# A change to a kernel

A Trainium2 kernel in raw Bass. Each change is traced through the code before it is run; then its result is given, and at the end why.

## The inputs

From the reference program:

~~~python
D_MODEL = 1024
BATCH = 1
SEQ = 1024
DEPTH = 1
DEC_BATCH = 1
DEC_SEQ = 256
PAST_LEN = 128
GRID_W = 64
D_MIX = D_MODEL
NA_HEADS = 8
NA_HEAD_DIM = D_MIX // 2 // NA_HEADS
NA_KH = 8
NA_KW = 16
DIFF_HEADS = 4
DIFF_HALF_DIM = D_MIX // 2 // DIFF_HEADS // 2
DIFF_V_DIM = 2 * DIFF_HALF_DIM
W_NA = NA_HEADS * NA_HEAD_DIM
W_DIFF = DIFF_HEADS * DIFF_V_DIM
D_IN = 3 * W_NA + 3 * W_DIFF
Q_BLOCK = 128
T5_BUCKETS = 32
T5_MAX_DIST = 128
N_EXPERTS = 16
CAPACITY_FACTOR = 2
D_EXPERT = 2816
EPS = 1e-6
kernel_name = 'hymba_na_diff_ec_encoder'
_drawn_inputs = setup_inputs
def setup_inputs(seed: int = 0) -> dict:
    key = jax.random.key(seed)
    ks = jax.random.split(key, 20)
    f32 = jnp.float32
    nrm = lambda k, shape, s: (jax.random.normal(k, shape, f32) * s)
    return {
        'x_prompt': nrm(ks[0], (BATCH, SEQ, D_MODEL), 1.0),
        'x_sample': nrm(ks[1], (DEC_BATCH, DEC_SEQ, D_MODEL), 1.0),
        'mix_norm_w': 1.0 + nrm(ks[2], (DEPTH, D_MODEL), 0.02),
        'w_in': nrm(ks[3], (DEPTH, D_MODEL, D_IN), D_MODEL ** -0.5),
        'na_rpb': nrm(ks[4], (DEPTH, NA_HEADS, 2 * NA_KH - 1, 2 * NA_KW - 1), 0.2),
        'na_norm_w': 1.0 + nrm(ks[5], (DEPTH, NA_HEAD_DIM), 0.02),
        't5_table': nrm(ks[6], (T5_BUCKETS, DIFF_HEADS), 0.2),
        'lambda_q1': nrm(ks[7], (DEPTH, DIFF_HALF_DIM), 0.1),
        'lambda_k1': nrm(ks[8], (DEPTH, DIFF_HALF_DIM), 0.1),
        'lambda_q2': nrm(ks[9], (DEPTH, DIFF_HALF_DIM), 0.1),
        'lambda_k2': nrm(ks[10], (DEPTH, DIFF_HALF_DIM), 0.1),
        'subln_w': 1.0 + nrm(ks[11], (DEPTH, DIFF_V_DIM), 0.02),
        'w_out': nrm(ks[12], (DEPTH, D_MIX, D_MODEL), D_MIX ** -0.5),
        'ffn_norm_w': 1.0 + nrm(ks[13], (DEPTH, D_MODEL), 0.02),
        'w_router': nrm(ks[14], (DEPTH, D_MODEL, N_EXPERTS), D_MODEL ** -0.5),
        'w_gate': nrm(ks[15], (DEPTH, N_EXPERTS, D_MODEL, D_EXPERT), D_MODEL ** -0.5),
        'w_up': nrm(ks[16], (DEPTH, N_EXPERTS, D_MODEL, D_EXPERT), D_MODEL ** -0.5),
        'w_down': nrm(ks[17], (DEPTH, N_EXPERTS, D_EXPERT, D_MODEL), D_EXPERT ** -0.5),
        'final_norm_w': 1.0 + nrm(ks[18], (D_MODEL,), 0.02),
    }
def setup_inputs(seed=0):
    import zlib
    import numpy as np
    out = dict(_drawn_inputs(seed))
    spreads = {}
    factors = {'na_norm_w': 3.61,
     'lambda_k1': 189.248,
     'lambda_q2': 6.619,
     'lambda_k2': 8.0,
     'subln_w': 5.106,
     'ffn_norm_w': 4.322,
     'final_norm_w': 24.401,
     'lambda_q1': 64.0}
    for name, (base, spread) in spreads.items():
        noise = np.random.default_rng([zlib.crc32(name.encode()), seed]).standard_normal(out[name].shape)
        drawn = base * np.exp(spread * noise) if base else spread * noise
        out[name] = __import__('jax').numpy.asarray(drawn.astype(out[name].dtype))
    for name, factor in factors.items():
        out[name] = (out[name] * factor).astype(out[name].dtype)
    return out
~~~

## The kernel

This version passes the check below. Parts that the changes do not touch are left out, as marked.

~~~python
import math
import numpy as np
import concourse.bass as bass
from concourse import mybir
from concourse.alu_op_type import AluOpType as ALU
F32 = mybir.dt.float32
F32R = mybir.dt.float32r
BF16 = mybir.dt.bfloat16
U32 = mybir.dt.uint32
ACT = mybir.ActivationFunctionType
AX_X = mybir.AxisListType.X
P = 128
D = 1024
KT = D // P
NPR, NSA = 1024, 256
T = NPR + NSA
TT = T // P
TPR = NPR // P
# ... lines 19 to 22 left out
JOBS = 4
NE, FF = 16, 2816
FT = FF // P
CP, CS = 2 * NPR // NE, 2 * NSA // NE
CT = CP + CS
EPS = 1e-6
SCALE = 0.125
# ... lines 30 to 33 left out
NAS = JOBS * TT
STEPS = JOBS8 * TT
CHUNKS = 6
WO_STEP = (3, 6, 8)
LAST = STEPS - TT
GR = NPR // GW
OC = 8
def na_window(t):
    if t >= TPR:
        return TPR, NSA
# ... lines 44 to 47 left out
def row_start(r):
    return min(max(r - NA_KH // 2, 0), GR - NA_KH)
def df_keys(t):
    return (0, NPR) if t < TPR else (NPR, NSA)
def step_blocks(s):
# ... lines 53 to 66 stand in the diff
def fill_end(s):
# ... lines 68 to 73 stand in the diff
UNIT_COLS = []
for _n, _c in ([((j, i), qk_cols(j, i)) for j in range(JOBS + 1) for i in (1, 0)]
               + [(("v", b), 2560 + b * P) for b in (0, 3, 1, 2)]
               + [((j, i), qk_cols(j, i)) for j in range(JOBS + 1, JOBS8) for i in (1, 0)]):
    UNIT[_n] = len(UNIT_COLS)
# ... lines 79 to 101 left out
FIN_GROUPS = ((7,), (8,), (9,), (0, 1), (2,), (3, 4), (5, 6))
# ... lines 103 to 106 left out
PARTS = 5
# ... lines 108 to 130 left out
def build(nc, x_prompt, x_sample, mix_norm_w, w_in, na_rpb, na_norm_w, t5_table, lambda_q1,
# ... lines 132 to 156 left out
    K = 1024
    BASE = (nc.sbuf_base + 63) // 64 * 64
    top = [0]
    def at(name, shape, dt, off):
        size = int(np.prod(shape[1:])) * (2 if dt == BF16 else 4)
        top[0] = max(top[0], off + size)
        return nc.alloc_sbuf_tensor_at(name, list(shape), dt, offset=BASE + off)
# ... lines 164 to 170 left out
    Kh = [at(f"K{b}_h", [P, T], F32R, (80 + 20 * b) * K) for b in range(2)]
    Kl = [at(f"K{b}_l", [P, T], F32R, (85 + 20 * b) * K) for b in range(2)]
    Qh = at("Qh", [P, T], F32R, 90 * K)
    Ql = at("Ql", [P, T], F32R, 95 * K)
    V = at("V", [P, TT, 512], F32, 110 * K)
# ... lines 176 to 189 left out
    TS = [at(f"TS{b}", [P, 2, 6, GW], F32, (155 + 8 * b) * K) for b in range(2)]
    TR = [at(f"TR{b}", [P, 2, GR, 3 * OC], F32, (166 + 3 * b) * K) for b in range(2)]
    BS = [at(f"BS{b}", [P, NSA + P], F32, 162 * K + 1536 * b) for b in range(2)]
    BT = [at("BT0", [P, 1920], F32, 166 * K), at("BT1", [P, 1920], F32, 150 * K)]
    E0 = 173 * K + 512
# ... lines 195 to 202 stand in the diff
    t5_x = at("t5_x", [DF_H * OC, 2 * NPR + GW], F32, E0 + 21 * K)
    t5_w = at("t5_w", [DF_H * OC, 2 * TPR - 1, 2 * GR - 1, OC], F32, E0)
    rpb_s = at("rpb_s", [P, P], F32, E0 + 16 * K)
    rpb_p = at("rpb_p", [P, P], F32, E0 + 16 * K + 512)
    lam_v = at("lam_v", [P, 4, NA_D], F32, E0 + 17 * K)
    lam_t = at("lam_t", [P, 4, NA_D], F32, E0 + 18 * K)
    t5_s = at("t5_s", [DF_H, 32], F32, E0 + 19 * K)
    t5_p = at("t5_p", [DF_H, 2 * NPR], F32, 80 * K)
    msk_c = at("msk_c", [P, P], F32, E0 + 19 * K + 512)
    msk_j = at("msk_j", [P, P], F32, E0 + 20 * K + 512)
    msk_w = at("msk_w", [P, 8, GW], F32, E0 + 29 * K)
    S0 = E0 + 31 * K
# ... lines 215 to 307 left out
    S = nc.alloc_psum_tensor("S", [P, 2, 1024], F32)
    PT = nc.alloc_psum_tensor("PT", [P, 2, 512], F32)
    OG = nc.alloc_psum_tensor("OG", [P, 2, 512], F32)
    O, G = OG[:, 0, :], OG[:, 1, :]
# ... lines 312 to 342 left out
    fill_ready, fill_hi, fill_split = sem("fill_ready"), sem("fill_hi"), sem("fill_split")
    scores_ready, scores_read = sem("scores_ready"), sem("scores_read")
# ... lines 345 to 350 left out
    out_ready, out_read = sem("out_ready"), sem("out_read")
# ... lines 352 to 402 left out
            return load_dst(n)[:, a % 8:a % 8 + b, :]
        return load_dst(n)[:, :, a:a + 256]
    def piece_conv(buf, g):
        w, _, a, b = PIECES[g % NPC]
# ... lines 407 to 412 stand in the diff
        @block.sync
        def _(sp):
            def va_piece(w):
                sp.dma_start(va_st[w][:, :, :], win[:, 1024 + 256 * w:1280 + 256 * w].rearrange("(k p) f -> p k f", p=P)
# ... lines 417 to 463 left out
            def df_sample_table(h):
                sp.dma_start(BS[h % 2][:, :], Fs_d[h, :, P - 1:P - 1 + NSA + P]).then_inc(bs_in[h % 2], 16)
# ... lines 466 to 470 left out
            sp.wait_ge(scores_read, 2 * TT)
            na_table(2)
            unit((3, 1), (3, 0))
            sp.wait_ge(scores_read, 4 * TT)
            na_table(3)
            unit((4, 1), (4, 0), ("v", 0), ("v", 3))
            sp.wait_ge(table_ready, JOBS)
# ... lines 478 to 487 left out
            sp.wait_ge(scores_read, 2 * (NAS + TT))
# ... lines 489 to 491 left out
            sp.wait_ge(scores_read, 2 * (NAS + 2 * TT))
# ... lines 493 to 514 left out
            sp.wait_ge(fill_ready, CHUNKS * JOBS8)
# ... lines 516 to 521 left out
            sp.wait_ge(out_ready, STEPS)
# ... lines 523 to 557 left out
        def _(pe):
            def turn(f, blocks):
                if f >= 2:
                    pe.wait_ge(turned_copied, f - 1)
                for m, src in enumerate(blocks):
                    mm = pe.transpose(PT[0:src.shape[1], f % 2, m * P:(m + 1) * P], src, identf[:, :])
                mm.then_inc(turned, 1)
# ... lines 565 to 567 left out
            def crosses(out, lhs_b, lhs_l, rhs_b, rhs_l, ks):
                for k in ks:
                    pe.matmul(out, lhs_b(k), rhs_l(k), start=False, stop=False)
                    mm = pe.matmul(out, lhs_l(k), rhs_b(k), start=False, stop=(k == KT - 1))
                return mm
            def v_tile(n, hi, mid, lo, t, split=None):
                if n >= 4:
                    pe.wait_ge(v_copied, n - 3)
                if n == V_B:
                    pe.wait_ge(scores_read, 2 * NAS)
                tok = slice(t * P, (t + 1) * P)
                out = S[:, n // 2 % 2, n % 2 * 512:n % 2 * 512 + 256]
# ... lines 580 to 582 left out
                mm = crosses(out, lambda k: hT_b[:, k, tok], lambda k: hT_l[:, k, tok], mid, lo, range(KT))
                mm.then_inc(v_ready, 1)
            def of_tile(w):
                return lambda k: w[:, k, :]
            def outer(w):
                return lambda k: w[:, :, k, :]
            def project(j, c, k0, k1):
                i, t0, ln = CHUNK[c]
# ... lines 591 to 600 stand in the diff
                if k1 == KT:
                    mm.then_inc(fill_ready, 1)
            def project_part(s, part):
                j, (c, k0, k1) = s // TT + 1, SHARE[s % TT]
# ... lines 605 to 620 stand in the diff
                q = slice(t * P, (t + 1) * P)
                for at_, key, ln in chunks:
                    kk = slice(k0 + key, k0 + key + ln)
                    for n, (a, b) in enumerate(((Qh, Kh), (Qh, Kl), (Ql, Kh))):
                        for hf in range(2):
                            rows = slice(64 * hf, 64 * hf + 64)
                            mm = pe.matmul(S[:, hf, at_:at_ + ln], a[rows, q], b[j % 2][rows, kk],
                                           start=(n == 0), stop=(n == 2))
                mm.then_inc(scores_ready, 1)
            def exp_blocks(s):
                t = s % TT
                if s >= NAS:
                    sums = E[:, 2 * (s % 2), :] if s < LAST else A
                    return [sums[:, b * P:(b + 1) * P] for b in range(df_keys(t)[1] // P)]
                nk = na_window(t)[1]
                return [En[:, 2 * (s % 2) + hf, b * P:(b + 1) * P] for hf in range(2) for b in range(nk // P)]
            def turn_exps(s, fills):
                blocks = exp_blocks(s)
                if 0 in fills:
                    if s < NAS:
                        pe.wait_ge(exp_done, 2 * (s + 1))
                    else:
                        pe.wait_ge(mixed, s - NAS + 1)
                for n in fills:
                    if blocks[4 * n:4 * n + 4]:
                        turn(F_TURN[s] + n, blocks[4 * n:4 * n + 4])
            def values(s):
# ... lines 648 to 662 stand in the diff
                        mm = pe.matmul(O[:, 0:P], PTs[:, b, :], V[:, k0 // P + b, cols],
                                       start=(b == 0), stop=(b == nk // P - 1))
# ... lines 665 to 671 stand in the diff
                for c in range(2):
                    turn(2 * t + c, [xin[t % 4][:, b * P:(b + 1) * P] for b in range(4 * c, 4 * c + 4)])
            x_tile_turn(0)
            for t in range(TT):
                if t + 1 < TT:
                    x_tile_turn(t + 1)
                if t == 0:
                    pe.wait_ge(va_rounded, 1)
                pe.wait_ge(turned_copied, 2 * (t + 1))
                v_tile(V_A + t, of_tile(va_h[0]), of_tile(va_b[0]), of_tile(va_l[0]), t, split=1 if t == 0 else None)
            pe.wait_ge(va_split, 2)
            for t in range(TT):
# ... lines 684 to 707 stand in the diff
            pe.wait_ge(w_split, 2 * UNIT["v", 2] + 2)
            for t in range(TT):
                v_tile(V_B + TT + t, of_tile(w2_h), of_tile(w2_b), of_tile(w2_l), t)
            for s in range(NAS, LAST):
                scores(s)
                if s - 2 >= NAS:
                    values(s - 2)
                project_part(s, 0)
                if s - 1 >= NAS:
                    turn_exps(s - 1, (0, 1))
                project_part(s, 1)
            for s in range(LAST, STEPS):
                scores(s)
                if s <= LAST + 1:
                    values(s - 2)
                if s == LAST:
                    turn_exps(s - 1, (0, 1))
# ... lines 725 to 736 left out
            def wo_half(t, c):
                if c == 0:
                    if t == 0:
                        pe.wait_ge(scores_read, 2 * STEPS)
# ... lines 741 to 744 left out
                for ks in ([(2 * m, 2 * m + 1) for m in range(KT // 2)] if t == 0 and c == 0 else [range(KT)]):
# ... lines 746 to 750 left out
                    for k in ks:
                        mm = pe.matmul(S[:, t % 2, cols], yT_b[:, t % 2, k, :], wo_l[:, k, cols],
                                       start=False, stop=(k == KT - 1))
                if c == 1:
                    mm.then_inc(mixed_ready, 1)
            def router(t):
                pe.wait_ge(turned_copied, wo_fill["h", t] + 2)
                if t == 0:
                    pe.wait_ge(wrt_in, 32)
                    pe.wait_ge(out_read, STEPS)
                else:
                    pe.wait_ge(logits_neg, t)
                for k in range(KT):
                    mm = pe.matmul(G[:, 0:NE], h2T[:, k, :], wrt[:, k, :],
                                   start=(k == 0), stop=(k == KT - 1))
                mm.then_inc(logits_ready, 1)
            def aff_turn(t):
# ... lines 768 to 770 left out
                pe.transpose(O[0:NE, 256:256 + P], aff[:, t, :], identf[:, :]).then_inc(aff_ps, 1)
# ... lines 772 to 789 left out
            pe.transpose(S[:, 0, 0:48], least[:, :], identf[0:48, 0:48]).then_inc(cutoff_ps, 1)
# ... lines 791 to 803 left out
            for t in range(TPR, TT):
# ... lines 805 to 807 left out
                mm = count(ranks[:, 1, TPR:TT, :], one,
                           chosen[:, 0, t, :].unsqueeze(1).to_broadcast([P, TT - TPR, NE]), last=t == TT - 1)
            mm.then_inc(pos_ps, 1)
            def index_list(n):
# ... lines 812 to 817 left out
                for t in range(2):
                    mm = pe.matmul(PT[:, 0, 8:8 + PARTS], ohs[:, t, :],
                                   NG[:, TPR + t, job(n - 1), 0:PARTS].rearrange("p a b -> p (a b)"),
                                   start=(t == 0), stop=(t == 1))
                mm.then_inc(idx_ps, 1)
            def x_turn(q, b):
                for m in range(2):
                    d = 2 * q + m
                    mm = pe.transpose(x_banks[b][:, m * CP:(m + 1) * CP], xe[:, d * P:(d + 1) * P], identf[:, :])
                if q % 2 == 0:
                    mm = pe.transpose(x_banks[b][:, 2 * CP:2 * CP + 4 * CS], xsm[:, q // 2, :], identf[:, :])
                mm.then_inc(xturned, 1)
            def y_turn(e, q):
                for m in range(2):
                    mm = pe.transpose(PT[:, q % 2, m * P:(m + 1) * P], yTe[:, (2 * q + m) % 4, :], identf[:, :])
                if e == NE - 1:
                    for m in range(2):
                        mm = pe.transpose(PT[0:CS, q % 2, 256 + m * P:256 + (m + 1) * P],
                                          yTs[:, (2 * q + m) % 4, :], identf[:, :])
                elif q % 2:
                    mm = pe.transpose(PT[:, 1, 2 * CP:2 * CP + 4 * CS], yTs[:, :, :].rearrange("p c n -> p (c n)"),
                                      identf[:, :])
                mm.then_inc(yturned, 1)
# ... lines 841 to 850 left out
            def gate_and_up(e, k0):
# ... lines 852 to 861 left out
                for k in (k0, k0 + 1):
                    pe.wait_ge(split, e * NPC + k + 1)
                    wlk, out = piece_conv(wl, e * NPC + k), gu_slot(e, k)
                    for m in range(2):
                        for kt in range(KT):
                            mm = low(out[:, m, :], wlk[:, kt, m * P:(m + 1) * P], Xb[:, kt, :], kt == KT - 1)
                    mm.then_inc(pieces_done, 1)
            def down_highs(e, ks, cs, last):
                half_ = (ks[0] - GU) // HALF
                for k in ks:
# ... lines 872 to 876 left out
                    for c in cs:
# ... lines 878 to 887 left out
                        for f in range(nf):
                            mm = pe.matmul(down_bank(e, d), whk[:, f, c * P:(c + 1) * P], hx[:, f0 + f, :],
                                           start=(f0 + f == 0), stop=(last and f0 + f == FT - 1), skip_group_check=True)
                return mm
            def down_lows(e, ks, cs, last):
                half_ = (ks[0] - GU) // HALF
                for k in ks:
# ... lines 895 to 899 left out
                    for c in cs:
                        for f in range(nf):
                            mm = low(down_bank(e, 4 * half_ + c), wlk[:, f, c * P:(c + 1) * P], hb[:, f0 + f, :],
                                     last and f0 + f == FT - 1)
                    if cs[-1] == 3 and last:
                        mm.then_inc(pieces_done, 1)
            def down(e, ks, cs, lows_first=False):
                if lows_first:
                    down_lows(e, ks, cs, False)
                    mm = down_highs(e, ks, cs, True)
                    if cs[-1] == 3:
                        mm.then_inc(pieces_done, len(ks))
# ... lines 912 to 963 left out
        def _(act):
            def va_round(w):
                act.wait_ge(va_in[w], 16)
                act.activation(va_h[w][:, :, :], va_st[w][:, :, :], ACT.Copy).then_inc(va_rounded, 1)
            def w_round(n, parts=(0, 1)):
                u = UNIT[n]
                act.wait_ge(w_in, 16 * (u + 1))
                if n[0] == "v":
                    if n[1] == 0:
                        act.wait_ge(fill_ready, CHUNKS * JOBS + 3)
                    elif n[1] == 3:
                        act.wait_ge(fill_ready, CHUNKS * (JOBS + 1))
                    else:
                        act.wait_ge(scores_read, 2 * 3 * TT)
                    b = n[1]
                    dst = w2_h[:, :, (b - 1) * P:b * P] if b in (1, 2) else w_h[1 if b == 0 else 0][:, :, :]
                else:
                    j, i = n
                    if j == JOBS + 1:
                        act.wait_ge(v_ready, V_B + TT)
                    elif j:
                        act.wait_ge(fill_ready, CHUNKS * (j - 1) + (3 if i else 6))
                    else:
                        act.wait_ge(v_ready, TT)
                    dst = w_h[i][:, :, :]
                for m in parts:
                    k = slice(m * KT // 2, (m + 1) * KT // 2)
                    act.activation(dst[:, k, :], w_st[:, k, :], ACT.Copy).then_inc(w_rounded, 1)
            def wo_round(m):
                act.wait_ge(wo_in[m % 3], 16 * (m // 3 + 1))
                act.activation(wo_h[:, 2 * m:2 * m + 2, :], wo_st[m % 3][:, :, :], ACT.Copy).then_inc(wo_rounded, 1)
            def h_round(t):
                for c in range(2):
                    f = F_X + 2 * t + c
                    act.wait_ge(turned, f + 1)
                    act.activation(hT_b[:, 4 * c:4 * c + 4, t * P:(t + 1) * P],
                                   PT[:, f % 2, :].rearrange("p (k n) -> p k n", k=4), ACT.Copy)
                    act.activation(hT_h[:, 4 * c:4 * c + 4, t * P:(t + 1) * P],
                                   PT[:, f % 2, :].rearrange("p (k n) -> p k n", k=4),
                                   ACT.Copy).then_inc(turned_hi, 1)
# ... lines 1004 to 1017 left out
            w_round((0, 1))
            w_round((0, 0))
            act.wait_ge(lam_sums, 2)
            act.activation(lam_s[:, 2:4], lam_s[:, 0:2], ACT.Exp).then_inc(lam_exp, 1)
            act.wait_ge(F_out, 16)
# ... lines 1023 to 1029 stand in the diff
                if c == 3:
                    w_round((1, 1))
            def step_project(s):
                j, (c, _, k1) = s // TT + 1, SHARE[s % TT]
                if j < JOBS8 and k1 == KT:
                    proj_round(j, c)
            def exps(s, hf):
                j, t, col = s // TT, s % TT, 2 * (s % TT) + hf
                e = En[:, 2 * (s % 2) + hf, 0:na_window(t)[1]] if s < NAS else E[:, 2 * (s % 2) + hf, 0:df_keys(t)[1]]
                if col == 0 and j >= 2:
                    act.wait_ge(y_stored, 16 * (j - 1))
                act.wait_ge(scores_read, 2 * s + hf + 1)
# ... lines 1042 to 1058 stand in the diff
                for hf in range(2):
                    act.activation(junk[0][:, 64 * hf:64 * hf + 64], PT[:, f % 2, 64 * hf:64 * hf + 64],
                                   ACT.Square, accum_out=sso[j % 2][:, t, hf:hf + 1])
                act.activation(o_all[j % 2][:, t, :], PT[:, f % 2, 0:P], ACT.Copy).then_inc(turned_copied, 1)
            def df_out(s):
                j, t = s // TT, s % TT
# ... lines 1065 to 1090 stand in the diff
            w_round((JOBS + 1, 1))
            for s in range(NAS, LAST):
                j, t = s // TT, s % TT
                exps(s, 0)
                if s - 2 >= NAS:
                    df_out(s - 2)
                exps(s, 1)
                if s - 1 >= NAS:
                    turned_copy(s - 1)
                step_project(s)
                if t in (1, 2) and j + 1 < JOBS8:
                    w_round((j + 1, 0), (t - 1,))
                if t in (6, 7) and j + 2 < JOBS8:
                    w_round((j + 2, 1), (t - 6,))
            for s in range(LAST, STEPS):
                exps(s, 0)
# ... lines 1107 to 1121 left out
            def y_round(t):
                for c in range(2):
# ... lines 1124 to 1127 left out
                    act.activation(yT_h[:, t % 2, 4 * c:4 * c + 4, :],
                                   PT[:, f % 2, :].rearrange("p (k n) -> p k n", k=4),
                                   ACT.Copy).then_inc(turned_hi, 1)
# ... lines 1131 to 1133 left out
            for t in range(TT + 2):
# ... lines 1135 to 1147 left out
                if t == TT:
                    act.wait_ge(logits_ready, TT - 1)
                    for c in range(2):
                        f = wo_fill["h", TT - 1] + c
                        act.wait_ge(turned, f + 1)
                        act.activation(h2T[:, 4 * c:4 * c + 4, :], PT[:, f % 2, :].rearrange("p (k n) -> p k n", k=4),
                                       ACT.Copy).then_inc(turned_copied, 1)
            def x_round(n, q, b):
# ... lines 1156 to 1159 left out
                act.activation(X[:, 2 * q:2 * q + 2, 0:CP],
                               x_banks[b][:, 0:2 * CP].rearrange("p (k n) -> p k n", k=2),
                               ACT.Copy).then_inc(x_hi, 1)
            def p_round(g):
# ... lines 1164 to 1167 left out
                act.activation(piece_conv(wh, g), piece_stage(g), ACT.Copy).then_inc(rounded, 1)
# ... lines 1169 to 1184 left out
            def low_copies(e, j):
                if j < GU:
                    act.activation((glo, ulo)[j % 2][:, :, :], gu_slot(e, j)[:, :, CT:2 * CT],
                                   ACT.Copy).then_inc(lows_copied, 1)
                elif j in (GU + HALF - 1, NPC - 1):
                    for c in (0, 2):
                        act.activation(ylo[:, c:c + 2, :], down_banks(e, 4 * (j == NPC - 1) + c)[:, :, CT:2 * CT],
                                       ACT.Copy).then_inc(lows_copied, 2)
# ... lines 1193 to 1197 left out
            for e in range(NE):
                for k in range(NPC):
# ... lines 1200 to 1205 left out
                    if 1 <= k <= GU:
# ... lines 1207 to 1210 left out
                        else:
                            act.wait_ge(hidden_made, n)
                            act.activation(hx[:, j - 1:j + 1, 0:CT], hh[:, :, :], ACT.Copy).then_inc(hidden_hi, 1)
# ... lines 1214 to 1239 left out
            act.activation(xe[:, :], xw[:, :], ACT.Copy, scale=rsx[:, TT:TT + 1]).then_inc(rows_done, 1)
        @block.vector
        def _(dve):
            own = Own(dve, dve_own)
            def t5_table_rows():
                for a, z, b in t5_runs():
                    dve.tensor_copy(t5_p[:, a:z], t5_s[:, b:b + 1].to_broadcast([DF_H, z - a]))
                dve.memset(t5_p[:, 2 * NPR - 1:2 * NPR], 0.0).then_inc(t5_ready, 1)
# ... lines 1248 to 1259 left out
            def w_lows(n, parts=(0, 1)):
                if n[0] == "v" and n[1] in (1, 2):
                    cols = slice((n[1] - 1) * P, n[1] * P)
                    hi, mid, lo = w2_h[:, :, cols], w2_b[:, :, cols], w2_l[:, :, cols]
                else:
                    i = (1 if n[1] == 0 else 0) if n[0] == "v" else n[1]
                    hi, mid, lo = w_h[i][:, :, :], w_b[i][:, :, :], w_l[i][:, :, :]
                for m in parts:
                    k = slice(m * KT // 2, (m + 1) * KT // 2)
                    dve.wait_ge(w_rounded, 2 * UNIT[n] + m + 1)
                    dve.tensor_copy(mid[:, k, :], w_st[:, k, :])
                    dve.tensor_tensor(lo[:, k, :], w_st[:, k, :], hi[:, k, :].bitcast(F32),
                                      ALU.subtract).then_inc(w_split, 1)
# ... lines 1273 to 1306 left out
            def v_copy(n, t, c0, cols):
                dve.wait_ge(v_ready, n + 1)
                dve.tensor_copy(V[:, t, c0:c0 + cols],
                                S[:, n // 2 % 2, n % 2 * 512:n % 2 * 512 + cols]).then_inc(v_copied, 1)
# ... lines 1311 to 1332 left out
            for t in range(TT):
                v_copy(V_A + TT + t, t, 256, 256)
                if t == 1:
                    w_lows((0, 1))
                if t == 6:
                    w_lows((0, 0))
# ... lines 1339 to 1342 left out
            dve.wait_ge(lam_exp, 1)
            own(dve.tensor_tensor(lam_s[:, 4:5], lam_s[:, 3:4], lam_s[:, 2:3], ALU.subtract))
            own.wait()
            own(dve.tensor_scalar(lam_s[:, 5:6], lam_s[:, 4:5], -LAMBDA_INIT, None, ALU.add))
            def proj_lows(j, c):
# ... lines 1348 to 1354 stand in the diff
                proj_lows(0, c)
                if c == 3:
                    w_lows((1, 1))
            def step_project(s):
                j, (c, _, k1) = s // TT + 1, SHARE[s % TT]
                if j < JOBS8 and k1 == KT:
                    proj_lows(j, c)
            def bias_max(s, hf, src, bias, dst):
                col = 2 * (s % TT) + hf
                dve.tensor_tensor_reduce(dst, src, bias, -1.0, BIG, ALU.add, ALU.min,
                                         nmax[:, col:col + 1]).then_inc(scores_read, 1)
            def na_bias(s):
                j, t = s // TT, s % TT
                nk = na_window(t)[1]
                if t == 0:
                    dve.wait_ge(table_ready, j + 1)
                if s == 0:
                    dve.wait_ge(turned, 2 * TT)
                    dve.wait_ge(squared, TT)
                    dve.wait_ge(W_out, 16 * OC)
# ... lines 1375 to 1399 stand in the diff
                n = V_B + t
                dve.wait_ge(v_ready, n + 1)
                dve.tensor_copy(V[:, t, :].rearrange("p (b c) -> p b c", b=4)[:, 0:4:3, :],
                                S[:, n // 2 % 2, n % 2 * 512:n % 2 * 512 + 256].rearrange("p (b c) -> p b c", b=2)
                                ).then_inc(v_copied, 1)
                if t in (1, 4):
                    w_lows(("v", 1 + t // 4))
            for t in range(TT):
                v_copy(V_B + TT + t, t, P, 256)
                if t == 1:
                    w_lows((JOBS + 1, 1))
            def mix(s):
                j, t = s // TT, s % TT
                nk = df_keys(t)[1]
                a = E[:, 2 * (s % 2), 0:nk]
# ... lines 1415 to 1424 left out
            def df_bias(s):
                j, t = s // TT, s % TT
                nk, tl = df_keys(t)[1], t if t < TPR else t - TPR
# ... lines 1428 to 1432 left out
                if s == NAS:
                    dve.wait_ge(turned_copied, F_OUT[NAS - 1] + 1)
                if s < LAST + 2:
                    dve.wait_ge(turned, fill_end(max(s - 2, NAS - 1)))
                else:
                    dve.wait_ge(mixed, s - 2 - NAS + 1)
                dve.wait_ge(scores_ready, s + 1)
                for c in range(2):
                    if t < TPR:
                        tab = BT[h % 2][:, (TPR - 1 - t) * P:(TPR - 1 - t) * P + nk]
                    else:
                        tab = BS[h % 2][:, (1 - tl) * P:(1 - tl) * P + nk]
# ... lines 1445 to 1475 left out
            def affT_copy(t):
                dve.wait_ge(aff_ps, t + 1)
                row, part = 32 * (t // 2 % 2 if t < TPR else 2), t // 4 if t < TPR else 1
                dve.tensor_copy(WK[row:row + NE, part, t % 2 * P:(t % 2 + 1) * P],
                                O[0:NE, 256:256 + P]).then_inc(affT_ready, 1)
# ... lines 1481 to 1509 left out
            for t in range(TT + 2):
# ... lines 1511 to 1533 left out
                if 1 <= t <= TT:
# ... lines 1535 to 1542 left out
                    for c in range(2 if u < TT - 1 else 0):
# ... lines 1544 to 1547 left out
                        dve.tensor_copy(h2T[:, 4 * c:4 * c + 4, :],
                                        PT[:, f % 2, :].rearrange("p (k n) -> p k n", k=4)).then_inc(turned_copied, 1)
# ... lines 1550 to 1595 left out
            def index_sum(n):
# ... lines 1597 to 1611 left out
                dve.tensor_reduce(gate[:, c, 1:2], PT[:, 0, 10:8 + PARTS], AX_X, ALU.add).then_inc(idx_ready, 1)
# ... lines 1613 to 1634 left out
            def low_sums(e, j):
                if j < GU:
                    n = e * EVICTS + j + 1
                    hi, lo = gu_slot(e, j)[:, :, 0:CT], (glo, ulo)[j % 2][:, :, :]
                    dve.wait_ge(lows_copied, n)
                    if j % 2 == 0:
                        dve.tensor_tensor(gg[:, :, :], hi, lo, ALU.add).then_inc(gate_added, 1)
                    else:
                        dve.tensor_tensor(uu[:, :, :], hi, lo, ALU.add).then_inc(up_added, 1)
# ... lines 1644 to 1718 left out
        def _(pool):
# ... lines 1720 to 1794 left out
            def heads(j, wide, w, col, t0=0, t1=TT):
# ... lines 1796 to 1803 left out
                if wide == NA_D:
                    pool.wait_ge(turned_copied, F_OUT[j * TT + t1 - 1] + 1)
                else:
                    pool.wait_ge(out_read, j * TT + t1)
# ... lines 1808 to 1827 left out
                pool.dma_start(y_d[t0 * P:t1 * P, col:col + P].rearrange("(t p) c -> p t c", p=P),
                               o_all[j % 2][:, t0:t1, :]).then_inc(y_stored if j < JOBS8 - 1 else y_rest_stored[t0 // 4], 16)
# ... lines 1830 to 1833 left out
            pool.dma_start(bass.AP(Fs_d.tensor, Fs_d.offset, [[NSA + 3 * P + 1, P], [P * (NSA + 3 * P), DF_H], [1, n]]),
                           F_d[:, NPR - NSA:NPR - NSA + n].unsqueeze(0).to_broadcast([P, DF_H, n])).then_inc(Fs_out, 16)
# ... lines 1836 to 1843 left out
            def list_constants():
# ... lines 1845 to 1847 left out
                pool.wait_ge(out_ready, STEPS)
# ... lines 1849 to 1951 left out
            def fin_scale(g):
                tiles = FIN_GROUPS[g]
                c = slice(tiles[0], tiles[-1] + 1)
                pool.wait_ge(fin_sq, FIN_ORDER.index(tiles[-1]) + 1)
                own(pool.tensor_scalar(rsx[:, c], ssx[:, c], 1.0 / D, EPS, ALU.mult, ALU.add))
                own.wait()
                pool.tensor_tensor(rsx[:, c], rsx[:, c], half[:, 0:len(tiles)], ALU.pow).then_inc(fin_rstd, len(tiles))
# ... lines 1959 to 2019 left out
~~~

## The check

Each version is built for the chip and then run in the instruction-level simulator with its race detector on. The run must end, and the outputs must be finite and agree with the reference within bounds. A version can fail by a data race, a semaphore race, a deadlock, NaN or inf, wrong values, a read of memory that it has not written, or a refusal by the build. The simulator fills memory that was never written with NaN and refuses most reads of bytes that still belong to an earlier tile. The race detector takes semaphore waits and drains, with what follows from them, as order. Queue order serves between TensorE's matmuls and transposes, except in the row-tile case below; on another engine it does not order a compute instruction's write after an earlier compute instruction's read, whatever the distance. It also counts as data races, when nothing orders them, two engines on one PSUM bank and 32-partition quadrant, reads included; two matmuls from different row tiles of one tiling mode into one bank and quadrant; and two Pool instructions in which different Q7 cores both read or both write the same 16 partitions, the cores being counted from each operand's start partition. A wait on an engine's compute instruction covers its earlier compute instructions. Most reads of SBUF or PSUM bytes last written under another tensor's name are refused, padding included.

## Change 1, to the kernel above

~~~diff
--- before.py
+++ after.py
@@ -53,14 +53,26 @@
     return 2 * na_blocks(s % TT) if s < NAS else df_keys(s % TT)[1] // P
 def attention_fills():
     n, turn, out = 2 * TT, {}, {}
-    for a, b in ((0, NAS), (NAS, STEPS)):
-        for s in range(a, b + 2):
-            if a <= s - 1 < b:
-                turn[s - 1] = n
-                n += -(-step_blocks(s - 1) // 4)
-            if b == NAS and s - 2 >= a:
-                out[s - 2] = n
+    def turned_out(*tiles):
+        nonlocal n
+        for s in tiles:
+            if s >= 0:
+                out[s] = n
                 n += 1
+    def turned_exps(*tiles):
+        nonlocal n
+        for s in tiles:
+            turn[s] = n
+            n += -(-step_blocks(s) // 4)
+    for a in range(0, NAS - 2, 2):
+        turned_out(a - 2)
+        turned_exps(a)
+        turned_out(a - 1)
+        turned_exps(a + 1)
+    turned_out(NAS - 4, NAS - 3)
+    turned_exps(NAS - 2, NAS - 1)
+    turned_out(NAS - 2, NAS - 1)
+    turned_exps(*range(NAS, STEPS))
     return turn, out, n
 F_X = 0
 F_TURN, F_OUT, F_WO = attention_fills()
@@ -68,6 +80,8 @@
     return F_TURN[s] + -(-step_blocks(s) // 4)
 CHUNK = [(1, 0, 512), (1, 512, 512), (1, NPR, NSA), (0, 0, 512), (0, 512, 512), (0, NPR, NSA)]
 SHARE = [(0, 0, 4), (0, 4, 8), (1, 0, 4), (1, 4, 8), (2, 0, 8), (3, 0, 4), (3, 4, 8), (4, 0, 4), (4, 4, 8), (5, 0, 8)]
+PAIR_SHARE = [[(c, k, k + 2) for k in (0, 2, 4, 6)] for c in (0, 1, 3, 4, 5)]
+PAIR_SHARE[2] = [(2, 0, 8), (3, 0, 3), (3, 3, 6), (3, 6, 8)]
 def qk_cols(j, i):
     return (0, 512)[i] + j * P if j < JOBS else 1536 + 512 * i + (j - JOBS) * P
 UNIT = {}
@@ -195,8 +209,9 @@
     En = at("En", [P, 4, 3 * P], F32, E0)
     E = at("E", [P, 4, 1024], F32, E0)
     A = at("A", [P, D], F32, 158 * K)
-    oTs = at("oTs", [P, P], F32, E0 + 10 * K)
+    oTs = [at(f"oTs{b}", [P, P], F32, E0 + (10 + b) * K) for b in range(2)]
     PTs = at("PTs", [P, 10, P], F32, E0 + 16 * K)
+    PTn = at("PTn", [P, 2, 6, P], F32, E0 + 15 * K)
     junk = [at("junk_na", [P, P], F32, E0 + 10 * K + 512), at("junk_df", [P, P], F32, E0 + 20 * K)]
     o_all = [at(f"o_all{b}", [P, TT, P], F32, E0 + (21 + 5 * b) * K) for b in range(2)]
     xin = [E[:, 0, :], E[:, 1, :], at("xin2", [P, D], F32, E0 + 21 * K)[:, :], at("xin3", [P, D], F32, E0 + 25 * K)[:, :]]
@@ -407,6 +422,14 @@
         if w == "d":
             return buf[:, g % NCV, 0:b * 512].rearrange("p (f n) -> p f n", n=512)
         return buf[:, g % NCV, :].rearrange("p (k f) -> p k f", f=256)
+    def fill_bank(j, c):
+        if j == 0:
+            return OG[:, c % 2, 0:CHUNK[c][2]]
+        if j <= JOBS and c == 2:
+            return O[:, 512 - NSA:512]
+        return G[:, 0:CHUNK[c][2]]
+    def out_cols(s):
+        return slice(s % 2 * P, s % 2 * P + P)
     def job(i):
         return slice(i, i + 1) if isinstance(i, int) else bass.ds(i, 1)
     with nc.Block() as block:
@@ -591,10 +614,10 @@
                 if k0 == 0:
                     pe.wait_ge(w_split, 2 * UNIT[j, i] + 2)
                     if j:
-                        pe.wait_ge(fill_split, CHUNKS * j + c)
+                        pe.wait_ge(fill_split, CHUNKS * j + (2 if j <= JOBS and c == 3 else c))
                     elif c >= 2:
                         pe.wait_ge(fill_split, c - 1)
-                out = OG[:, 1 if j else c % 2, 0:ln]
+                out = fill_bank(j, c)
                 highs(out, lambda k: w_h[i][:, k, :], lambda k: hT_h[:, k, t0:t0 + ln], range(k0, k1))
                 mm = crosses(out, lambda k: w_b[i][:, k, :], lambda k: w_l[i][:, k, :],
                              lambda k: hT_b[:, k, t0:t0 + ln], lambda k: hT_l[:, k, t0:t0 + ln], range(k0, k1))
@@ -605,16 +628,21 @@
                 if j < JOBS8:
                     m = (k0 + k1) // 2
                     project(j, c, *((k0, m), (m, k1))[part])
+            def pair_project(a, n):
+                c, k0, k1 = PAIR_SHARE[a % TT // 2][n]
+                project(a // TT + 1, c, k0, k1)
             def scores(s):
                 j, t = s // TT, s % TT
-                if s:
+                if s >= NAS:
                     pe.wait_ge(scores_read, 2 * s)
+                elif s >= 2:
+                    pe.wait_ge(scores_read, 2 * s - 2)
                 pe.wait_ge(fill_split, CHUNKS * j + (4 if t < 4 else 5 if t < TPR else 6))
                 if s in (0, NAS):
                     pe.wait_ge(v_copied, V_B if s == 0 else V_END)
                 if s < NAS:
                     kt0, nk = na_window(t)
-                    k0, chunks = kt0 * P, [(0, 0, nk)]
+                    k0, chunks = kt0 * P, [(512 * (s % 2), 0, nk)]
                 else:
                     k0, nk = df_keys(t)
                     chunks = [(a, a, min(512, nk - a)) for a in range(0, nk, 512)]
@@ -648,15 +676,17 @@
                 j, t = s // TT, s % TT
                 cols = slice(j % JOBS * P, j % JOBS * P + P)
                 pe.wait_ge(turned_copied, fill_end(s))
-                if s:
+                if s >= NAS:
                     pe.wait_ge(out_read, s)
+                elif s >= 2:
+                    pe.wait_ge(out_read, s - 1)
                 if s < NAS:
                     kt0, nb = na_window(t)[0], na_blocks(t)
                     for b in range(nb):
                         for hf in range(2):
-                            mm = pe.matmul(O[64 * hf:64 * hf + 64, 0:P],
+                            mm = pe.matmul(O[64 * hf:64 * hf + 64, out_cols(s)],
                                            V[:, kt0 + b, cols.start + 64 * hf:cols.start + 64 * hf + 64],
-                                           PTs[:, hf * nb + b, :], start=(b == 0), stop=(b == nb - 1))
+                                           PTn[:, s % 2, hf * nb + b, :], start=(b == 0), stop=(b == nb - 1))
                 else:
                     k0, nk = df_keys(t)
                     for b in range(nk // P):
@@ -665,7 +695,7 @@
                 mm.then_inc(out_ready, 1)
             def out_turn(s):
                 pe.wait_ge(out_read, s + 1)
-                turn(F_OUT[s], [oTs[:, :]])
+                turn(F_OUT[s], [oTs[s % 2][:, :]])
             pe.wait_ge(ident_ready, 1)
             def x_tile_turn(t):
                 pe.wait_ge(normed, t + 1)
@@ -684,24 +714,41 @@
                 v_tile(V_A + TT + t, of_tile(va_h[1]), of_tile(va_b[1]), of_tile(va_l[1]), t)
             for c in range(CHUNKS):
                 project(0, c, 0, KT)
-            for s in range(NAS):
-                scores(s)
-                if s >= 2:
-                    values(s - 2)
-                project_part(s, 0)
-                if s >= 1:
-                    turn_exps(s - 1, (0, 1))
-                project_part(s, 1)
-                if s >= 2:
-                    out_turn(s - 2)
+            for a in range(0, NAS - 2, 2):
+                scores(a)
+                scores(a + 1)
+                if a:
+                    values(a - 2)
+                    values(a - 1)
+                pair_project(a, 0)
+                if a:
+                    out_turn(a - 2)
+                pair_project(a, 1)
+                turn_exps(a, (0, 1))
+                pair_project(a, 2)
+                if a:
+                    out_turn(a - 1)
+                pair_project(a, 3)
+                turn_exps(a + 1, (0, 1))
+            scores(NAS - 2)
+            scores(NAS - 1)
+            values(NAS - 4)
+            values(NAS - 3)
+            pair_project(NAS - 2, 0)
+            out_turn(NAS - 4)
+            for n in (1, 2):
+                pair_project(NAS - 2, n)
+            out_turn(NAS - 3)
+            pair_project(NAS - 2, 3)
+            turn_exps(NAS - 2, (0, 1))
+            turn_exps(NAS - 1, (0, 1))
             values(NAS - 2)
-            turn_exps(NAS - 1, (0,))
-            out_turn(NAS - 2)
             pe.wait_ge(w_split, 2 * UNIT["v", 3] + 2)
             pair = outer(wkq_h), outer(wkq_b), outer(wkq_l)
             v_tile(V_B, *pair, 0)
             values(NAS - 1)
             v_tile(V_B + 1, *pair, 1)
+            out_turn(NAS - 2)
             out_turn(NAS - 1)
             for t in range(2, TT):
                 v_tile(V_B + t, *pair, t)
@@ -1023,7 +1070,7 @@
             def proj_round(j, c):
                 i, t0, ln = CHUNK[c]
                 act.wait_ge(fill_ready, CHUNKS * j + c + 1)
-                act.activation((Kh[j % 2] if i else Qh)[:, t0:t0 + ln], OG[:, 1 if j else c % 2, 0:ln], ACT.Copy,
+                act.activation((Kh[j % 2] if i else Qh)[:, t0:t0 + ln], fill_bank(j, c), ACT.Copy,
                                scale=(1.0 if i else SCALE)).then_inc(fill_hi, 1)
             for c in range(CHUNKS):
                 proj_round(0, c)
@@ -1042,17 +1089,19 @@
                 act.activation(e, e, ACT.Exp, scale=-1.0, bias=nmax[:, col:col + 1],
                                accum_out=lsum[:, j % 2, t, hf:hf + 1]).then_inc(exp_done, 1)
             def turned_copy(s):
-                if s:
+                if s >= NAS:
                     act.wait_ge(out_ready, s)
-                nb = step_blocks(s)
+                elif s >= 2:
+                    act.wait_ge(out_ready, s - 1)
+                nb, to = step_blocks(s), PTs if s >= NAS else PTn[:, s % 2, :, :]
                 for n in range(0, nb, 4):
                     m, f = min(4, nb - n), F_TURN[s] + n // 4
                     act.wait_ge(turned, f + 1)
-                    act.activation(PTs[:, n:n + m, :], PT[:, f % 2, 0:m * P].rearrange("p (k n) -> p k n", n=P),
+                    act.activation(to[:, n:n + m, :], PT[:, f % 2, 0:m * P].rearrange("p (k n) -> p k n", n=P),
                                    ACT.Copy).then_inc(turned_copied, 1)
             def oT_copy(s):
                 act.wait_ge(out_ready, s + 1)
-                act.activation(oTs[:, :], O[:, 0:P], ACT.Copy).then_inc(out_read, 1)
+                act.activation(oTs[s % 2][:, :], O[:, out_cols(s)], ACT.Copy).then_inc(out_read, 1)
             def na_out(s):
                 f, j, t = F_OUT[s], s // TT, s % TT
                 act.wait_ge(turned, f + 1)
@@ -1065,26 +1114,35 @@
                 act.wait_ge(out_ready, s + 1)
                 act.activation(junk[1][:, :], O[:, 0:P], ACT.Square, accum_out=sso[j % 2][:, t, 0:1])
                 act.activation(o_all[j % 2][:, t, :], O[:, 0:P], ACT.Copy).then_inc(out_read, 1)
-            for s in range(NAS):
-                j, t = s // TT, s % TT
-                exps(s, 0)
-                exps(s, 1)
-                if s >= 2:
-                    oT_copy(s - 2)
-                if s >= 1:
-                    turned_copy(s - 1)
-                step_project(s)
-                if s >= 2:
-                    na_out(s - 2)
-                if t in (1, 2):
-                    w_round((j + 1, 0), (t - 1,))
-                if t in (6, 7):
-                    w_round((j + 2, 1) if j < JOBS - 1 else ("v", 0), (t - 6,))
-            w_round(("v", 3))
+            for a in range(0, NAS, 2):
+                j, q = a // TT, a % TT // 2
+                exps(a, 0)
+                exps(a, 1)
+                if a:
+                    oT_copy(a - 2)
+                    oT_copy(a - 1)
+                exps(a + 1, 0)
+                if q == 2:
+                    proj_round(j + 1, 2)
+                if a:
+                    na_out(a - 2)
+                exps(a + 1, 1)
+                if a < NAS - 2:
+                    turned_copy(a)
+                if a:
+                    na_out(a - 1)
+                proj_round(j + 1, PAIR_SHARE[q][3][0])
+                if a == NAS - 2:
+                    w_round(("v", 3))
+                    turned_copy(a)
+                turned_copy(a + 1)
+                if q < 2:
+                    w_round((j + 1, 0), (q,))
+                if q == 3:
+                    w_round((j + 2, 1) if j < JOBS - 1 else ("v", 0))
             oT_copy(NAS - 2)
-            turned_copy(NAS - 1)
+            oT_copy(NAS - 1)
             na_out(NAS - 2)
-            oT_copy(NAS - 1)
             na_out(NAS - 1)
             for b in (1, 2):
                 w_round(("v", b))
@@ -1348,7 +1406,7 @@
                 i, t0, ln = CHUNK[c]
                 hi, lo = (Kh[j % 2], Kl[j % 2]) if i else (Qh, Ql)
                 dve.wait_ge(fill_hi, CHUNKS * j + c + 1)
-                dve.scalar_tensor_tensor(lo[:, t0:t0 + ln], OG[:, 1 if j else c % 2, 0:ln], 1.0 if i else SCALE,
+                dve.scalar_tensor_tensor(lo[:, t0:t0 + ln], fill_bank(j, c), 1.0 if i else SCALE,
                                          hi[:, t0:t0 + ln].bitcast(F32), ALU.mult,
                                          ALU.subtract).then_inc(fill_split, 1)
             for c in range(CHUNKS):
@@ -1375,25 +1433,29 @@
                 if s >= 2:
                     dve.wait_ge(turned, fill_end(s - 2))
                 dve.wait_ge(scores_ready, s + 1)
+                c0 = 512 * (s % 2)
                 for hf in range(2):
                     e = En[:, 2 * (s % 2) + hf, :]
                     if t < TPR:
                         tab = TB[j % 2][:, slice(2, 5, 2) if t == 0 else slice(0, 3, 2) if t == TPR - 1 else slice(1, 4),
                                         hf, :]
-                        bias_max(s, hf, S[:, hf, 0:nk].rearrange("p (b n) -> p b n", n=P), tab,
+                        bias_max(s, hf, S[:, hf, c0:c0 + nk].rearrange("p (b n) -> p b n", n=P), tab,
                                  e[:, 0:nk].rearrange("p (b n) -> p b n", n=P))
                     else:
                         row = 2 - 2 * (t - TPR)
-                        bias_max(s, hf, S[:, hf, 0:nk],
+                        bias_max(s, hf, S[:, hf, c0:c0 + nk],
                                  TS[j % 2][:, hf, row:row + nk // GW, :].rearrange("p r c -> p (r c)"), e[:, 0:nk])
-            for s in range(NAS):
-                j, t = s // TT, s % TT
-                na_bias(s)
-                step_project(s)
-                if t in (1, 2):
-                    w_lows((j + 1, 0), (t - 1,))
-                if t in (6, 7):
-                    w_lows((j + 2, 1) if j < JOBS - 1 else ("v", 0), (t - 6,))
+            for a in range(0, NAS, 2):
+                j, q = a // TT, a % TT // 2
+                na_bias(a)
+                na_bias(a + 1)
+                if q == 2:
+                    proj_lows(j + 1, 2)
+                proj_lows(j + 1, PAIR_SHARE[q][3][0])
+                if q < 2:
+                    w_lows((j + 1, 0), (q,))
+                if q == 3:
+                    w_lows((j + 2, 1) if j < JOBS - 1 else ("v", 0))
             w_lows(("v", 3))
             dve.wait_ge(out_ready, NAS)
             for t in range(TT):
~~~

### Trace

1. Hunks in order.
- `attention_fills`: renumbers the PT turns for pairs of steps.
- `PAIR_SHARE`: five pairs of tiles per job, four project calls each. Pair 2 carries chunk 2 and chunk 3.
- `oTs` becomes two buffers. `PTn` is a new SBUF buffer [P, 2, 6, P].
- `fill_bank`: chunk 2 of jobs 1 to JOBS goes to `O[:, 256:512]`. `out_cols`: even step columns 0:128, odd step 128:256.
- `project`: new bank, and the wait on `fill_split` for chunk 3.
- `pair_project`, and `scores` with columns `512 * (s % 2)` of S.
- `values`: `out_read` wait relaxed to `s - 1`, output in `out_cols(s)`, `PTn` as moving operand.
- `out_turn`, then the PE loop over pairs.
- ACT: `proj_round`, `turned_copy`, `oT_copy`, and the pair loop.
- DVE: `proj_lows`, `na_bias`, and the pair loop.

2. Turn numbers against PE order. For a = 0: exps(0), exps(1). For a = 2: out(0), exps(2), out(1), exps(3). The PE emits `out_turn(a - 2)`, `turn_exps(a)`, `out_turn(a - 1)`, `turn_exps(a + 1)`. At a = NAS-2 = 38: out(36), out(37), exps(38), exps(39), then out(38), out(39). The numbering gives the same, and ACT drains PT in the same order: `na_out(a - 2)`, `turned_copy(a)`, `na_out(a - 1)`, `turned_copy(a + 1)`. From NAS on, `turned_exps(*range(NAS, STEPS))` advances n as the old loop did, without out turns. The counts agree.

3. Is there a cycle of waits? `scores(a + 1)` waits `scores_read` >= 2a, which the previous pair gives. `na_bias(a + 1)` waits `turned` >= fill_end(a-1), issued by the PE in the previous trip. `exps(a + 1, 0)` follows. For q = 2, `proj_round(j + 1, 2)` waits for fill 2, issued before `out_turn(a - 2)`. Chunk 3 waits `fill_split` >= 6j+2, so it need not wait for chunk 2, which sits in another bank. `w_round((j + 2, 1))` at q = 3 wants `fill_ready` >= 6(j+1)+3, met at q = 2. `w_round(("v", 3))` wants 6*(JOBS+1), and job 4's chunk 5 is complete at pair (38, 39) before it. No cycle shows on the printed lines.

4. S: [P, 2, 1024] fp32 is 8 KiB, so hf and s % 2 choose four separate banks. `scores(s)` for s >= 2 waits `scores_read` >= 2s-2, which covers both halves of step s-2, the last user of that bank. The row tiles for hf 0 and hf 1 also stay in different banks. Clean.

5. SBUF. `PTn` takes E0+15K to E0+21K: 2*6*128*4 = 6144 bytes. `En` ends at E0+6K, `oTs[1]` is E0+11K to E0+11.5K, `junk_na` sits at E0+10.5K to E0+11K, and `o_all[0]` begins at E0+21K. `t5_w` has 15*31*8*4 = 14880 bytes, below 15K. The constants at E0+16K upward already lay under `PTs`. `turned_copy(s)` writes `PTn[:, s % 2]` after `out_ready` >= s-1, so values(s-2) has read that slot. Each slot is written under its own name before values reads it. `oTs[s % 2]` is rewritten by `oT_copy(s)` after ACT's `na_out(s - 2)` waited for turn F_OUT[s-2], hence after the PE read. Covered.

6. O. `OG` is [P, 2, 512] fp32, so O is exactly one 2 KiB bank. Even and odd outputs and chunk 2's fill all lie in that bank, over all four quadrants. Does anything keep PE writes there apart from ACT reads?

Trip a = 2: the PE issues `scores(2)`, `scores(3)`, `values(0)`, `values(1)`. `values(1)` waits `turned_copied` >= fill_end(1). Its `out_read` wait is skipped because s < 2. ACT runs `exps(2, 0)`, `exps(2, 1)`, then `oT_copy(0)`, which waits `out_ready` >= 1. `values(0)` alone satisfies that, while `values(1)` may still be writing O[:, 128:256]. The Trainium skill's PSUM page says the hardware neither arbitrates nor stalls, and that different columns of one bank × quadrant still collide.

7. Could an earlier wait order them? Before `oT_copy(0)`, ACT waits `scores_read` >= 5 and 6. Those come from `na_bias(2)`, which waits `scores_ready` >= 3 and `turned` >= fill_end(0). Both are PE instructions older than `values(0)`. ACT's `turned_copied` for step 1 goes the other way: it releases `values(1)` and says nothing of its completion. In the reverse direction, `values(1)` has no wait on `oT_copy(0)`.

Middle trip a = 20: `values(19)` waits `out_read` >= 18, that is up to `oT_copy(17)`; `oT_copy(18)` waits `out_ready` >= 19, which is values(18). Neither follows the other. The old loop's `pe.wait_ge(out_read, s)` kept each values after the previous copy, and that wait is gone. The pair is therefore unordered in every trip from a = 2.

8. The fill into the same bank, at a = 4: `values(2)`, `values(3)`, then `pair_project(4, 0)` = `project(1, 2, 0, 8)` writes `O[:, 256:512]`. Its waits are `w_split` and `fill_split` >= 6+2 = 8, the latter met by chunk 1 of job 1. Neither mentions `out_read`. ACT meanwhile reads O in `oT_copy(2)` and `oT_copy(3)`. This is a second unordered pair on bank O, and a long one: eight k, three products of 256 columns each. Its `start` flag only clears bits for outputs that are already complete, so it harms no values.

Afterwards DVE's `proj_lows(1, 2)` reads O. In trip a = 6 `values(4)` waits `turned_copied` and `out_read` >= 3, neither of which is the DVE read. Whether another path covers that need not be settled.

9. The end: `values(NAS - 2)`, then `values(NAS - 1)` waits `out_read` >= NAS-2 only, while `oT_copy(NAS - 2)` may read O. Same fault. G is not involved: chunk 3 waits for chunk 1's split.

10. Weighing. Numbering, waits, S and SBUF close. In O, `oT_copy(0)` against `values(1)` is the earliest fault. It is a pair of different engines on one bank and four quadrants with no wait between them in either direction, and the detector counts that by order whatever the columns. The chunk 2 fill repeats it. No deadlock or value fault was found ahead of it. The forecast is a data race on the O bank.

Verdict before the run: it fails with a data race (chance of passing: 5 in 100).

### Result

The version failed with a data race.

~~~text
PsumBankConflict: PSUM bank conflict (core 0): Activation READ(OG) and the earlier PE WRITE(OG) both use PSUM bank 6, partitions 0-31, and nothing orders them: the earlier instruction is PE instruction #771 and engine Activation is only synchronized with PE instructions through #766.
Prior Instruction I-2023 :  PE Matmult out=[dt.float32@OG_set+128:[[1024, 64], [1, 128]]] in=[dt.float32@PTn_93_set+1024:[[1536, 128], [1, 128]], dt.float32@V_58_set+1024:[[5120, 128], [1, 64]]] start_tensor_calc=False stop_tensor_calc=True tile_size=(128, 64) tile_position=(0, 0) 
Current Instruction I-26327 : ACT Activation wait:S[out_ready]>=1 out=[dt.float32@oTs0_90_set:[[128, 128], [1, 128]]] in=[dt.float32@OG_set:[[1024, 128], [1, 128]], 0, 1, 0] func=ActivationFunctionType.Copy  update:S[out_read]++1
~~~

## Trying a fix

Steps 6 to 9 found this fault. The message's ACT read of OG is `oT_copy(0)` after `out_ready` >= 1, and its PE write at OG+128 is `values(1)`, instruction #771, while ACT is synchronized only through #766. A repair must order both directions, plus both sides of chunk 2's fill in `O`.

~~~diff
--- before.py
+++ after.py
@@ -631,4 +631,6 @@
             def pair_project(a, n):
                 c, k0, k1 = PAIR_SHARE[a % TT // 2][n]
+                if c == 2:
+                    pe.wait_ge(out_read, a)
                 project(a // TT + 1, c, k0, k1)
             def scores(s):
@@ -680,5 +682,7 @@
                     pe.wait_ge(out_read, s)
                 elif s >= 2:
-                    pe.wait_ge(out_read, s - 1)
+                    pe.wait_ge(out_read, s - s % 2)
+                    if s % TT == 4:
+                        pe.wait_ge(fill_split, CHUNKS * (j + 1) + 3)
                 if s < NAS:
                     kt0, nb = na_window(t)[0], na_blocks(t)
@@ -1101,5 +1105,5 @@
                                    ACT.Copy).then_inc(turned_copied, 1)
             def oT_copy(s):
-                act.wait_ge(out_ready, s + 1)
+                act.wait_ge(out_ready, s + 2 - s % 2)
                 act.activation(oTs[s % 2][:, :], O[:, out_cols(s)], ACT.Copy).then_inc(out_read, 1)
             def na_out(s):
~~~

Both copies of a pair now follow both `values`, the next pair follows both copies, and chunk 2's fill follows `out_read` >= a. `values` at t = 4 follows chunk 2's split, so the DVE read is closed too. Each new wait is met by work issued earlier, including `values(NAS - 1)` at the end, so no cycle shows. The remaining risk is the wider `PTn` range over the constants near E0+19K, whose readers are partly left out. Chance of passing: 85 in 100.

The patched version failed with a data race.

~~~text
RaceCondition: Single-core race (core 0)
WRITE(junk_na_94) without proper synchronization with prior op WRITE(junk_na_94) which is Activation instruction #392, but this WRITE is only synchronized with Activation instructions through #390.
Prior Instruction I-26938 : ACT Activation wait:S[turned]>=119 out=[dt.float32@junk_na_94_set:[[128, 128], [1, 64]], dt.float32@sso1_121_set+12:[[20, 128], [1, 1]]] in=[dt.float32@PT_set:[[1024, 128], [1, 64]], 0, 1, 0] func=ActivationFunctionType.Square 
Current Instruction I-26944 : ACT Activation wait:S[turned]>=120 out=[dt.float32@junk_na_94_set:[[128, 128], [1, 64]], dt.float32@sso1_121_set+14:[[20, 128], [1, 1]]] in=[dt.float32@PT_set+512:[[1024, 128], [1, 64]], 0, 1, 0] func=ActivationFunctionType.Square 
~~~

### A second try, on top of the first

The bank fault no longer shows; another race that it hid does. Both ACT Squares write columns 0:64 of `junk_na`. `sso1` +12 and +14 with `turned` >= 119 and 120 give `na_out(36)` and `na_out(37)`, fills 118 and 119. `turned_out(NAS - 4, NAS - 3)` makes them adjacent. `out_turn(37)` waits `out_read` >= 38, which is `oT_copy(37)`, and `turned_copied` >= 118; neither covers fill 118's copy, matching #390 before #392. Elsewhere an exps fill lies between. `na_out(38)` and `na_out(39)` are adjacent too: change 1 put `oT_copy(NAS - 1)` before `na_out(NAS - 2)`, so `out_read` covers nothing there. The repair can make each Square follow the preceding `na_out`; a wait on `turned_copied` inside `na_out` serves both places.

~~~diff
--- before.py
+++ after.py
@@ -1109,4 +1109,5 @@
             def na_out(s):
                 f, j, t = F_OUT[s], s // TT, s % TT
+                act.wait_ge(turned_copied, f)
                 act.wait_ge(turned, f + 1)
                 for hf in range(2):
~~~

A count of f means that every fill before f is copied, so the previous `na_out`, Squares included, is complete before the next Square. ACT has issued all those copies by then, since it drains fills in numbered order, so the wait cannot block for good. ACT's later increments follow it in ACT's order. What remains is the hand-over at NAS, where `E` overlays `oTs`, `junk_na` and `PTn`; the waits on `turned_copied` and `out_ready` appear to cover it. Chance of passing: 86 in 100.

The patched version passed the check.

The check confirms both repairs together. The wait in `na_out` is the only line that differs between the second failing run and the passing one; the four waits of the first patch were tested only as a group. No chip ran the patched version. It cures both faults but over-orders: `na_out` waits on the preceding copy in every trip, where only steps 37 and 39 needed it. On the printed lines a second `junk_na` buffer chosen by `s % 2` would serve instead. "ACT has issued all those copies" is false on printed lines: `h_round` increments `turned_hi`, so the first 20 counts come from left-out code. PE and ACT overlap on O is given up.

## Why change 1 failed

The rule that decides the first fault stands in the check's statement and on the PSUM page: two engines on one bank and quadrant need an order, whatever the columns. Before the change, `pe.wait_ge(out_read, s)` made each copy finish before the next `values`.

The runs showed a second fault. On ACT, queue order alone does not order two writes of the same bytes for the check; a wait or a drain has to cover the earlier one. Before the change, `oT_copy(NAS - 1)` stood after `na_out(NAS - 2)`, and `out_turn` waited for its `out_read`, so the last two `na_out` calls were ordered through the PE. For steps NAS-4 and NAS-3, an exps fill lay between the two out fills.

A chip can be harmed by the first fault where the two accesses overlap in time: the Trainium skill's PSUM page measures a PE write against a ScalarE read as `PSUM_COLLISION`, with wrong data mostly read. The second touches only scratch that no printed line reads.

The trace in hindsight. The forecast was right. Steps 6 and 7 decided it. Step 9's "waits `out_read` >= NAS-2 only" leaves out `turned_copied` >= fill_end(NAS-1) and the waits before it, on `w_split` and in `v_tile(V_B)`; on the printed lines none of them orders `oT_copy(NAS - 2)`, so its conclusion stands.

The trace missed the second fault. Step 5 places `junk_na` in memory and step 2 lists out(36), out(37) and out(38), out(39) as neighbours, but neither asks what orders the scratch writes of two adjacent `na_out` calls. Step 10's "Numbering, waits, S and SBUF close" is therefore false for SBUF: the writes of `junk_na` were unordered.

Step 8's fill against `oT_copy` and the DVE read it left open were mended along with the first pair, so no run showed either as a fault by itself. The absence of a cycle in step 3 is borne out only with the added waits: the patched version ran to its end.

To carry over. When two outputs are packed into one PSUM bank and a wait is relaxed to let them run as a pair, check each engine's read of the bank against every PE write to the same 32-partition quadrant of it, whatever the columns: the reader must be ordered after the last writer and the next writer after the reader. Then check every scratch buffer that the paired calls share, since moving the calls may have taken away what ordered its writes, as it did here.
